# A change to a kernel

A Trainium2 kernel in raw Bass. Each change is traced through the code before it is run; then its result is given, and at the end why.

## The inputs

From the reference program:

~~~python
D_MODEL = 1024
BATCH = 1
SEQ = 512
DEPTH = 2
CHUNK = 64
Q_BLOCK = 128
PLE_DIM = 256
MIX_WIDTH = D_MODEL // 2
POOL_WINDOWS = (2, 4, 8, 16)
POOL_GROUPS = len(POOL_WINDOWS)
POOL_GROUP_DIM = MIX_WIDTH // POOL_GROUPS
CONV_WIDTH = 3
ATTN_HEADS = 4
ATTN_HEAD_DIM = MIX_WIDTH // (2 * ATTN_HEADS)
ATTN_V_DIM = 2 * ATTN_HEAD_DIM
ATTN_QK_WIDTH = ATTN_HEADS * 2 * ATTN_HEAD_DIM
ATTN_V_WIDTH = ATTN_HEADS * ATTN_V_DIM
N_BRANCHES = 3
D_IN = 4 * MIX_WIDTH + 2 * ATTN_QK_WIDTH + ATTN_V_WIDTH + N_BRANCHES * D_MODEL
D_FF = 4 * D_MODEL
EPS = 1e-6
NEG_INF = -1e30
DEPTH_2 = 1
ROPE_THETA = 500000.0
NEG = -1e30
MLA_HEADS = 8
MLA_NOPE = 64
MLA_ROPE = 32
MLA_QK = MLA_NOPE + MLA_ROPE
MLA_V = 64
MLA_Q_LORA = 768
MLA_KV_LORA = 256
NSA_HEADS = 8
NSA_KV_GROUPS = 2
NSA_REP = NSA_HEADS // NSA_KV_GROUPS
NSA_HEAD = 64
NSA_ROT = NSA_HEAD // 4
CMP_LEN = 32
CMP_STRIDE = 16
CMP_HIDDEN = 256
SEL_LEN = 64
SEL_TOP = 8
SEL_Q_BLOCK = 64
WINDOW = 256
N_NSA_BRANCH = 3
N_BRANCH = 2
def setup_inputs(seed=0):
    out = dict(first_inputs(seed))
    for name, value in second_inputs(seed + 1).items():
        if name != "x":
            out[name + "_2"] = value
    return out
def setup_inputs(seed=0):
    import zlib
    import numpy as np
    out = dict(_drawn_inputs(seed))
    spreads = {}
    factors = {'lam_q1': 6.374,
     'lam_q2': 4.282,
     'norm_ple_g': 3.674,
     'ada_b_2': 7.103,
     'norm1_gain_2': 8.0,
     'mla_q_a_gain_2': 8.0,
     'mla_w_q_b_2': 7.754,
     'mla_kv_a_gain_2': 22.473,
     'mla_q_gain_2': 8.0,
     'mla_k_gain_2': 8.0,
     'nsa_q_gain_2': 8.0,
     'nsa_kc_gain_2': 8.0,
     'nsa_ks_gain_2': 35.486,
     'nsa_kw_gain_2': 30.709,
     'cmp_pos_k_2': 8.0,
     'cmp_w1_k_2': 8.0,
     'cmp_w2_k_2': 8.0,
     'cmp_pos_v_2': 8.0,
     'cmp_w1_v_2': 4.433,
     'cmp_w2_v_2': 3.607,
     'norm2_gain_2': 8.0}
    for name, (base, spread) in spreads.items():
        noise = np.random.default_rng([zlib.crc32(name.encode()), seed]).standard_normal(out[name].shape)
        drawn = base * np.exp(spread * noise) if base else spread * noise
        out[name] = __import__('jax').numpy.asarray(drawn.astype(out[name].dtype))
    for name, factor in factors.items():
        out[name] = (out[name] * factor).astype(out[name].dtype)
    return out
~~~

## The kernel

This version passes the check below. Parts that the changes do not touch are left out, as marked.

~~~python
import math
from contextlib import ExitStack
import numpy as np
import concourse.bass as bass
from concourse import mybir
P = 128
S = 512
D = 1024
KT = D // P
DEPTH = 2
QB = S // P
UNIT = 2048
# ... lines 13 to 21 left out
def stages():
# ... lines 23 to 28 left out
    out += [("lora0", 1, 2), ("misc", 1, 1), ("lora1", 3, 2), ("mla_kv", 1, 8), ("mla_q0", 1, 0),
            ("mla_q1", 1, 0), ("mla_q2", 1, 4), ("gate_mla0", 1, 2), ("gate_mla1", 3, 2), ("nsa_c", 1, 2), ("nsa_q", 2, 2),
            ("nsa_kv", 2, 2), ("out_mla", 2, 4), ("gate_nsa0", 1, 2), ("gate_nsa1", 3, 2), ("out_nsa", 2, 4), ("w_out", 4, 2)]
# ... lines 32 to 35 left out
ALONG = {0: ("gate_b0", 0), 1: ("gate_b1", 0), DEPTH: ("gate_mla1", 2), DEPTH + 1: ("gate_nsa1", 2)}
def bank_table():
    banks, turns, seen = [], [], [0] * 8
    for name, units, tiles in stages():
        for i in range(units * tiles):
            b = i % {"gate_b0": 2, "gate_b1": 2, "gate_mla1": 1, "gate_nsa1": 1}.get(name, 4)
# ... lines 42 to 73 left out
def program(nc, weights, ada, c_row_d, vecs_d, consts_d, x_t, p_t, pool_w, cmp_w1, cmp_w2, positions, out):
    F32, F32R, I32 = mybir.dt.float32, mybir.dt.float32r, mybir.dt.int32
    ALU, ACT, AX = mybir.AluOpType, mybir.ActivationFunctionType, mybir.AxisListType
    ST, NU = stream_table()
# ... lines 78 to 81 left out
    with ctx:
# ... lines 83 to 85 left out
        w_hi = [sb(f"w_hi{i}", [P, UNIT], F32R) for i in range(2)]
        w_lo = [sb(f"w_lo{i}", [P, UNIT], F32R) for i in range(2)]
# ... lines 88 to 132 left out
        spread, spread_2 = qx[:, 2, :], qx[:, 3, :]
        r_mix, bias_mix = small[:, 20:24], stat[:, 56:60]
        r_kv, bias_q, bias_k = stat[:, 56:60], stat[:, 60:64], stat[:, 68:72]
        flat = psum.rearrange("p a n -> p (a n)")
        lora_part, ffn_part = (x.rearrange("p a n -> p (a n)") for x in (vt, qt))
        misc_part = lora_part[:, 512:]
        offset_parts = [lora_part, misc_part, ffn_part]
        offset_terms = [x[:, 0:cols] for x, cols in zip(offset_parts, (256, 56, 256))]
        c_row, c_tanh = (kt[:, 2 * i:2 * i + 2, :].rearrange("p a n -> p (a n)") for i in range(2))
        squares_of_heads = (pT[0], pT[1], T[2], T[3])
        sems = {}
        def sem(name):
            if name not in sems:
                sems[name] = ctx.enter_context(nc.semaphore(name))
            return sems[name]
        def V(name, k=0, r=slice(0, P)):
            at, _ = VT[name]
            return vecs[r, at + k:at + k + 1]
        def V_range(name):
            at, width = VT[name]
            return vecs[:, at:at + width]
        def windows(which):
            return pads[:, 2 * which:2 * which + 2, :].rearrange("p a n -> p (a n)")[:, 0:16 * 64]
        def first_layer(i):
            x = (merged[:, 0:4, :], merged[:, 4:8, :], kt[:, :, :], qx[:, :, :])[i]
            return x.rearrange("p a n -> p (a n)")
        def C(name, r=slice(0, P), lo=0, hi=None):
# ... lines 160 to 165 stand in the diff
            def __init__(self):
                self.n, self.open = {}, []
            def next(self, name):
                self.n[name] = self.n.get(name, 0) + 1
                value = self.n[name]
                for i, per, _ in self.open:
                    value = value + i * per[name]
                return sem(name), value
            def enter(self, i, per):
                self.open.append((i, per, dict(self.n)))
            def leave(self, turns):
                _, per, before = self.open.pop()
                for name in set(self.n) | set(per):
                    assert self.n.get(name, 0) - before.get(name, 0) == per.get(name, 0), name
# ... lines 180 to 185 stand in the diff
            return (sem("quarter_high"), k + 1) if k < 3 else (sem("hi_made"), 1)
        def quarter_low(k):
            return (sem("quarter_low"), k + 1) if k < 3 else (sem("lo_made"), 1)
        def tile_done(g, off4=0):
            return sem("tile_done"), g + 1 + 4 * off4
        def bank_free(g):
            return sem(f"bank_free{BANK[g]}")
        def evacuated(g, off4=0):
            return bank_free(g), TURN[g] + 1 + off4
        def bank(g):
            return ps[BANK[g]]
        def ada_index(l, down, ch, i):
            if l == 0:
                return 4 * ch + i + (2 if down else 0)
            return None if down else 2 * ch + i + 16
        def diff_steps():
            out = []
            for hd in range(4):
                for b in range(QB):
                    w = (b + 1) * P
                    out.append(dict(
                        kind="diff", w=w, masks=(),
                        sets=[(qt[64 * c:64 * c + 64, hd, b * P:(b + 1) * P],
                               kt[64 * c:64 * c + 64, hd, 0:w]) for c in range(2)],
                        values=[[vt[:, j, hd * P:(hd + 1) * P] for j in range(b + 1)]],
                        out=[ps[7][:, b * P:(b + 1) * P]], first=True, last=True,
# ... lines 212 to 274 left out
        def applied(which, s):
            done = [x for a in ATTENTION[:which] for x in a] + ATTENTION[which][:max(0, s + 1)]
            return sum(x["kind"] != "cmp" for x in done)
        MC = [sum(len(x["sets"]) for a in ATTENTION[:i] for x in a) for i in range(len(ATTENTION) + 1)]
        def pieces(which):
# ... lines 280 to 284 left out
            if which > DEPTH:
                share = ([0, 3, 3, 2, 0, 2, 1, 2] + [3, 3, 2, 1, 2, 0, 2] + [2, 2, 2, 0, 2, 1, 1] + [2, 2, 0, 3, 3, 2])
                every = [(i // tiles, i % tiles, k) for i in range(units * tiles) for k in range(KT)]
                assert len(share) == n and sum(share) == len(every)
# ... lines 289 to 319 left out
        def turns(which, s):
            return sum(1 if x["kind"] == "diff" else 2 for x in ATTENTION[which][:s])
        TURNS = [sum(turns(w, len(ATTENTION[w])) for w in range(i)) for i in range(len(ATTENTION) + 1)]
# ... lines 323 to 328 left out
        def over(x, n):
            return x.unsqueeze(2).to_broadcast([P, x.shape[1], n])
        def ss(i):
            return stat[:, 8 * (i % 2):8 * (i % 2) + 8]
        def std(i):
            return stat[:, 16 + 8 * (i % 2):24 + 8 * (i % 2)]
        def squares(i):
            return wide[:, i % 2, :]
        def normed(i):
            return wide[:, 2 + i % 2, :].rearrange("p (a n) -> p a n", a=8)
        def q_bank(t):
            return flat[:, 768 * t:768 * t + 768]
        def copies(x, n):
            return x.unsqueeze(1).to_broadcast([P, n, x.shape[-1]])
        block = ctx.enter_context(nc.Block())
        @block.sync
        def _(sp):
            def inc(x):
                return x[0], 16
            for k in range(KT):
                if k < 4:
                    at = slice(k * S, (k + 1) * S)
                    sp.dma_start(raw[0][:, at], weights[0][:, at]).then_inc(*inc(quarter_loaded(k)))
                if k < 2:
                    sp.dma_start(h[:, k, :], x_t[:, k, :]).then_inc(sem(f"h_loaded{k}"), 16)
                elif k % 2 == 0:
                    sp.dma_start(h[:, k:k + 2, :], x_t[:, k:k + 2, :]).then_inc(sem(f"h_loaded{k}"), 16)
# ... lines 356 to 362 stand in the diff
                if (b - a) % 2:
                    unit(a)
                    a += 1
                if a == b:
                    return
# ... lines 368 to 379 stand in the diff
                sp.dma_start(out[t], h[:, t, :]).then_inc(sem("stored"), 16)
            sp.wait_ge(sem("stored"), 16 * KT)
        @block.gpsimd
        def _(pool):
            c = Counts()
            def seq(ins):
                ins.then_inc(sem("pool_seq"), 1)
                pool.wait_ge(*c.next("pool_seq"))
            pos = merged[:, 0, 0:QB + 1]
            turn, ang, t0, t1, hi, lo = (merged[:, i, 0:120] for i in range(1, 7))
            posi = merged[:, 7, 0:QB + 1].bitcast(I32)
            pool.dma_start(posi, positions).then_inc(sem("pos_loaded"), 16)
            pool.wait_ge(sem("pos_loaded"), 16)
            pool.wait_ge(sem("consts_loaded"), 16)
            seq(pool.tensor_copy(pos, posi))
            def wrap(x, r, y):
                seq(pool.tensor_scalar(r, x, MAGIC, None, ALU.add))
                seq(pool.tensor_scalar(r, r, MAGIC, None, ALU.subtract))
                seq(pool.tensor_tensor(y, x, r, ALU.subtract))
            digits = 15915494309189533576888376337251436203445964574046 * 2 ** 80 // 10 ** 50
            parts = [float(digits >> (66 - 12 * k) & 4095) / 2.0 ** (14 + 12 * k) for k in range(5)]
            seq(pool.tensor_tensor(ang.rearrange("p (b n) -> p b n", n=24),
                                   pos.unsqueeze(2).to_broadcast([P, QB + 1, 24]),
                                   C("freq").unsqueeze(1).to_broadcast([P, QB + 1, 24]), ALU.mult))
            seq(pool.tensor_scalar(t0, ang, 4097.0, None, ALU.mult))
            seq(pool.tensor_tensor(t1, t0, ang, ALU.subtract))
            seq(pool.tensor_tensor(hi, t0, t1, ALU.subtract))
# ... lines 407 to 410 left out
                    seq(pool.tensor_scalar(t0, half, part, None, ALU.mult))
                    wrap(t0, t1, turn if first else t0)
                    if not first:
                        seq(pool.tensor_tensor(turn, turn, t0, ALU.add))
                    first = False
            for table, shift in ((0, 0.25), (1, 0.0)):
                dst = trig[:, table, :, :].rearrange("p b n -> p (b n)")
                seq(pool.tensor_scalar(t0, turn, shift, None, ALU.add))
                seq(pool.tensor_scalar(t1, t0, MAGIC, None, ALU.add))
                seq(pool.tensor_scalar(t1, t1, MAGIC, None, ALU.subtract))
                pool.tensor_tensor(dst, t0, t1, ALU.subtract).then_inc(sem("turns_made"), 1)
                pool.wait_ge(sem("turns_made"), table + 1)
            def offsets(i, shift):
                n, cols = OFFSETS[i], offset_terms[i].shape[-1]
                x = offset_parts[i][:, 0:KT * cols]
                w = x
                if i == 2:
                    pool.wait_ge(*loaded(n))
                    w = raw[n % 2][:, 0:KT * cols]
                else:
                    pool.dma_start(x, weights[n][:, 0:KT * cols]).then_inc(sem("offset_loaded"), 16)
                    pool.wait_ge(sem("offset_loaded"), 16 * i + 16)
                ins = pool.tensor_tensor(x.rearrange("p (k n) -> p k n", k=KT),
                                         w.rearrange("p (k n) -> p k n", k=KT),
                                         mod[:, shift:shift + KT].unsqueeze(2).to_broadcast([P, KT, cols]), ALU.mult)
                for m in (4, 2, 1):
# ... lines 437 to 446 stand in the diff
        @block.scalar
        def _(act):
            c = Counts()
            def split(n, g, off2=0, off4=0):
                if n >= NU:
                    return
                act.wait_ge(*loaded(n, off2))
                if n >= 2:
# ... lines 455 to 460 stand in the diff
            def run(name, tile, per=None, loop=False, first=0, last=None):
                n0, g0, units, tpu = ST[name]
                last = units if last is None else last
                def body(u, off2, off4):
                    n, g = n0 + u, g0 + u * tpu
                    split(n + 1, g, off2, off4)
                    for j in range(tpu):
                        tile(u * tpu + j, g + j, off4, 4 * off4 if not isinstance(off4, int) else 0)
                if not loop:
                    for u in range(first, last):
                        body(u, 0, 0)
                    return
                with act.Fori(0, units // 2) as i:
                    c.enter(i, per or {})
                    for u in range(2):
                        body(u, i, i * (tpu // 2))
                    c.leave(units // 2)
            norms = 0
            def square(k, *ready):
                act.wait_ge(*ready)
                if k >= 2:
                    act.wait_ge(sem("sq_added"), 7 * norms + max(1, k - 2))
                act.activation(pT[k % 2][:, :], h[:, k, :], ACT.Square).then_inc(sem("sq_made"), 1)
            def norm_std():
                nonlocal norms
                norms += 1
                act.wait_ge(*c.next("norm_summed"))
                act.activation(small[:, 16:20], ps[7][:, 0:QB], ACT.Sqrt, scale=1.0 / D, bias=C("eps"))\
                    .then_inc(sem("std_made"), 1)
            def norm_root():
# ... lines 491 to 493 left out
                act.activation(spread, ps[7][:, :], ACT.Sqrt, scale=1.0 / D, bias=C("eps")).then_inc(sem("r_spread"), 1)
            def gained(dst, k, gain, *ready):
                if ready:
                    act.wait_ge(*ready)
                act.activation(dst[:, k, :], h[:, k, :], ACT.Copy, scale=gain).then_inc(sem("xhi_made"), 1)
            def norm_high(shift, between, used=None):
                act.wait_ge(*c.next("norm_spread"))
                act.activation(spread, ps[7][:, :], ACT.Copy).then_inc(sem("r_spread"), 1)
# ... lines 502 to 508 left out
            def attention(which, between=None):
# ... lines 510 to 512 left out
                n0, g0, _, tpu = ST[along[0]] if along else (0, 0, 0, 0)
                def exps(s):
# ... lines 515 to 520 left out
                    for j in range(2):
                        m = 2 * s + j
                        for a in range(n):
                            at, k, t = slice(a * w, (a + 1) * w), maximum_at(which, s) + n * j + a, total_at(which, s) + n * j + a
                            ins = act.activation(probs(which, m)[:, at], score_bank(m)[:, at], ACT.Exp,
                                                 bias=small[:, k:k + 1], scale=1.0, accum_out=small[:, t:t + 1])
                        ins.then_inc(sem("exp_done"), 1)
                def copy(s, j, x):
# ... lines 529 to 536 left out
                    act.activation(dst, src, ACT.Copy).then_inc(sem("pT_made"), 1)
                def weigh(s):
# ... lines 539 to 542 left out
                    for a in range(n):
                        p, k = probs(which, 2 * s + 1)[:, a * w:(a + 1) * w], scale_at(s) + a
                        ins = act.activation(p, p, ACT.Copy, scale=small[:, k:k + 1])
# ... lines 546 to 552 left out
                for s in range(len(steps) + 2):
                    if s >= 2 and steps[s - 2]["closes"] and not diff:
                        act.wait_ge(sem("pv_done"), applied(which, s - 2))
                        act.activation(y_hi[:, steps[s - 2]["tile"], :], ps[7][:, :], ACT.Copy)\
                            .then_inc(sem("xhi_made"), 1)
                    if s < len(steps):
# ... lines 559 to 564 left out
                        for u, j, k in plan[s]:
                            if j == k == 0:
                                split(n0 + u + 1, g0 + u * tpu)
                            if k == KT - 1 and not diff:
                                to_gate(along[1] + tpu * u + j, g0 + tpu * u + j, 0, 0)
                    if diff and 1 <= s <= len(steps):
                        for u, j, k in plan[s - 1]:
                            if k == KT - 1:
                                to_gate_times(tpu * u + j, g0 + tpu * u + j)
            def to_gate(t, g, off4, to):
                act.wait_ge(*tile_done(g, off4))
                dst = gate[:, t, :] if isinstance(to, int) else gate[:, bass.ds(t + to, 1), :]
                src = bank(g)[:, :] if isinstance(to, int) else bank(g)[:, :].unsqueeze(1)
                act.activation(dst, src, ACT.Tanh, scale=0.5).then_inc(bank_free(g), 1)
            def to_gate_times(t, g):
                act.wait_ge(*evacuated(g))
                act.activation(gate[:, t, :], gate[:, t, :], ACT.Tanh, scale=0.5).then_inc(sem("gated"), 1)
            def run_tokens(name, tile, first=None, second=True, tiles=QB):
                n0, g0, units, _ = ST[name]
                for p in range(units // 2):
                    if n0 == p == 0:
                        act.wait_ge(*loaded(1))
                        for j, done in ((0, "half_high"), (1, "hi_made")):
                            at = slice(2 * S * j, 2 * S * (j + 1))
                            act.activation(w_hi[1][:, at], raw[1][:, at], ACT.Copy).then_inc(sem(done), 1)
                    elif p == 0 or second:
                        split(n0 + 2 * p + 1, g0 + 4 * p)
                    if p == 0 and first:
                        first()
                    if n0 + 2 * p + 2 < NU:
# ... lines 595 to 600 stand in the diff
                pass
            def merged_high(t, g, off4, to):
                x_high(a_hi[:, t, :], T[2 + t % 2][:, :], scale=0.5)
            def load_ada(k):
                if k is not None:
                    if not isinstance(k, int) or k:
                        act.wait_ge(sem("ada_acc"), k)
                    act.dma_start(ada_w[:, :], ada[k]).then_inc(sem("ada_loaded"), 16)
            act.dma_start(vecs[:, 0:KT], vecs_d[:, 0:KT]).then_inc(sem("gain_loaded"), 16)
            act.dma_start(vecs[:, KT:], vecs_d[:, KT:]).then_inc(sem("vecs_loaded"), 16)
            act.wait_ge(sem("stat_zeroed"), 1)
            act.activation(stat[:, 1:2], stat[:, 0:1], ACT.Copy)
            def quarter(k):
                at = slice(k * S, (k + 1) * S)
                act.wait_ge(*quarter_loaded(k))
                act.activation(w_hi[0][:, at], raw[0][:, at], ACT.Copy).then_inc(quarter_high(k)[0], 1)
            quarter(0)
            act.wait_ge(sem("gain_loaded"), 16)
            for k in range(KT):
                act.wait_ge(sem(f"h_loaded{k if k < 2 else k - k % 2}"), 16)
                gained(a_hi, k, V("mix0", k))
                if 0 < k < 4:
                    quarter(k)
            def first_sums():
                for k in range(KT):
                    square(k, sem("vecs_loaded"), 16)
                act.wait_ge(*c.next("lam_summed"))
                act.activation(small[:, 8:12], ps[6][:, 0:4], ACT.Exp).then_inc(sem("lam_exp"), 1)
                norm_std()
            for l in range(DEPTH):
                act.dma_start(wsmall[:, :], pool_w[l]).then_inc(sem("small_loaded"), 16)
                def turned(i):
# ... lines 633 to 635 left out
                    act.activation(dst, by_four(ps[6 + i % 2][:, :]), ACT.Copy, scale=gain)\
                        .then_inc(sem("qk_made"), 1)
                def qk(i, g):
# ... lines 639 to 641 left out
                    act.activation(std(i), ss(i), ACT.Sqrt, scale=1.0 / 64, bias=bias_mix[:, i % 4:i % 4 + 1])\
                        .then_inc(sem("hstd_made"), 1)
                    if i == 0:
                        act.wait_ge(*c.next("norm_spread"))
                        act.activation(spread, ps[7][:, :], ACT.Copy).then_inc(sem("r_spread"), 1)
# ... lines 647 to 651 left out
                def value(t, g):
                    act.wait_ge(*tile_done(g))
                    act.activation(vt[:, t, :], bank(g)[:, :], ACT.Copy, scale=r_mix[:, t:t + 1])\
# ... lines 655 to 663 left out
                def gate_and_mixed(t, g, off4, to):
                    to_gate_times(t, g)
                    for m in (t - 4, t - 3) if t in (4, 6) else ():
                        act.wait_ge(*c.next("mixed"))
                        act.activation(y_hi[:, m, :], ps[6 + m % 2][:, :], ACT.Copy, scale=V(f"pool_scale{l}", m))\
# ... lines 669 to 677 left out
                act.activation(stat[:, 16:32], stat[:, 0:16], ACT.Sqrt, scale=1.0 / P, bias=C("eps"))\
                    .then_inc(sem("hstd_made"), 1)
                def gate_and_head(t, g, off4, to):
                    to_gate_times(t, g)
                    for hd in (t - 4, t - 3) if t in (4, 6) else ():
                        act.wait_ge(*c.next("turned"))
                        act.activation(y_hi[:, hd, :], ps[6 + hd % 2][:, :], ACT.Copy, scale=scaled[:, l:l + 1])\
# ... lines 685 to 688 left out
                def next_tile(t, g, off4, to):
                    if t == 2:
                        act.wait_ge(sem("c_loaded"), 16 * (l + 1))
                        act.activation(c_tanh, c_row, ACT.Tanh, scale=0.5).then_inc(sem("c_tanh"), 1)
# ... lines 693 to 696 left out
                n0, g0, _, _ = ST[f"mlp{l}"]
                def up(ch):
                    for i in range(2):
                        load_ada(ada_index(l, False, ch, i))
                        for u in range(2):
                            split(n0 + u + 1, g0 + 2 * u, 4 * ch + i, 4 * ch + i)
                            if isinstance(ch, int) and ch == i == u == 0:
                                norm_root()
                            for j in range(2):
# ... lines 706 to 709 left out
                                act.activation(a_hi[:, t + 4 * i, :], T[2 + t % 2][:, :], ACT.Copy)\
                                    .then_inc(sem("xhi_made"), 1)
                def down(ch, i, squares=False):
                    load_ada(ada_index(l, True, ch, i))
                    for u in range(2):
                        split(n0 + 4 + u + 1, g0 + 8 + 2 * u, 4 * ch + i, 4 * ch + i)
# ... lines 716 to 728 left out
                if l == DEPTH - 1:
                    act.wait_ge(sem("turns_made"), 2)
                    act.activation(qx[:, 0, 0:240], qx[:, 0, 0:240], ACT.Sin, scale=6.283185)\
                        .then_inc(sem("tables_made"), 1)
                act.wait_ge(sem("p_loaded"), 16 * (l + 1))
                for t in range(2):
                    act.activation(y_hi[:, t, :], pads[:, 2 + t, 0:S], ACT.Copy).then_inc(sem("xhi_made"), 1)
# ... lines 736 to 738 left out
                def projected(t, g, off4, to):
# ... lines 740 to 742 left out
                    act.activation(proj[:, t, :], bank(g)[:, :], ACT.Copy).then_inc(bank_free(g), 1)
                run(f"ple_proj{l}", projected)
                def ple(t, g, off4, to):
                    act.wait_ge(*evacuated(g))
                    act.activation(T[t % 2][:, :], T[t % 2][:, :], ACT.Tanh, scale=0.5)\
# ... lines 748 to 764 left out
            for t in range(2):
                act.wait_ge(sem("latent"), t + 1)
                act.activation(pT[t][:, :], T[t][:, :], ACT.Square).then_inc(sem("squares_made"), 1)
                act.activation(f_hi[:, t, :], T[t][:, :], ACT.Copy, scale=V("kv_a", t)).then_inc(sem("xhi_made"), 1)
            def lora_in(t, g, off4, to):
# ... lines 770 to 772 left out
                act.activation(f_hi[:, t, :], bank(g)[:, :], ACT.Copy, scale=V("q_a", t - 2)).then_inc(sem("xhi_made"), 1)
                if t == 5:
                    act.wait_ge(sem("kv_summed"), 1)
                    act.activation(r_kv, ps[4][:, 0:QB], ACT.Sqrt, scale=1.0 / 256, bias=C("eps"))\
# ... lines 777 to 782 left out
            def evict_heads(i):
                at = slice(i % 4 * P, i % 4 * P + P)
                r = slice(0, MLA_D)
                for half in range(2):
# ... lines 787 to 795 left out
                    act.activation(dst, src, ACT.Copy, scale=V("mla_k", 0, r) if i < 4 else scaled[r, 4:5])\
                        .then_inc(sem("heads_made"), 1)
            def next_high(n):
                act.wait_ge(*loaded(n))
                act.wait_ge(*c.next("half_done"))
                act.activation(w_hi[n % 2][:, :], raw[n % 2][:, :], ACT.Copy).then_inc(sem("hi_made"), 1)
# ... lines 802 to 804 left out
            for t in range(QB):
                act.wait_ge(*tile_done(g + 2 * t))
                act.activation(squares(t)[:, 0:S], bank(g + 2 * t)[:, :], ACT.Square, scale=r_kv[:, t:t + 1])\
                    .then_inc(sem("squares_made"), 1)
                act.wait_ge(*tile_done(g + 2 * t + 1))
                act.activation(vt[:, t, :], bank(g + 2 * t + 1)[:, :], ACT.Copy, scale=r_kv[:, t:t + 1])\
                    .then_inc(bank_free(g + 2 * t + 1), 1)
                act.wait_ge(*c.next("ss_made"))
                act.activation(std(t), ss(t), ACT.Sqrt, scale=1.0 / MLA_D, bias=bias_k[:, t:t + 1])\
# ... lines 814 to 824 left out
            for t in range(QB):
# ... lines 826 to 830 left out
                act.activation(std(t), ss(t), ACT.Sqrt, scale=1.0 / MLA_D, bias=bias_q[:, t:t + 1])\
# ... lines 832 to 835 left out
            def first_gates(i):
# ... lines 837 to 839 left out
                if i == 0:
                    evict_heads(7)
                    act.activation(gt[:, :, :], misc_t[:, :, 0:24], ACT.Tanh, scale=0.5).then_inc(sem("g_tanh"), 1)
# ... lines 843 to 846 left out
            def turned(i):
                act.wait_ge(*c.next("turned"))
                at, bk = slice(i % 4 * P, i % 4 * P + P), by_four(ps[6 + i % 2][:, :])
                if i < 4:
                    act.activation(qt[:, :, at], bk, ACT.Copy, scale=scaled[:, 5:6]).then_inc(sem("qk_made"), 1)
                else:
                    act.activation(kt[:, 0, at], bk[:, 0, :], ACT.Copy, scale=V("nsa_ks"))
                    act.activation(kt[:, 1, at], bk[:, 1, :], ACT.Copy, scale=V("nsa_kw")).then_inc(sem("qk_made"), 1)
            def nsa_block(i, g):
# ... lines 856 to 859 left out
                if i >= 4:
                    act.activation(vt[:, i - 4, 0:256], bank(g)[:, 256:512], ACT.Copy)
                act.wait_ge(*c.next("ss_made"))
                act.activation(std(i)[:, 0:n], ss(i)[:, 0:n], ACT.Sqrt, scale=1.0 / 64, bias=C("eps"))\
# ... lines 864 to 868 left out
            act.activation(pT[0][:, 0:256], ps[4][:, 0:256], ACT.Tanh, scale=0.5).then_inc(sem("hid_tanh"), 1)
            r = slice(0, CMP_W)
            def compressed():
# ... lines 872 to 875 left out
                act.activation(kt[r, 2, 256:384], ps[5][r, 0:P], ACT.Copy).then_inc(sem("vc_made"), 1)
                act.wait_ge(sem("kc_summed"), 1)
                act.activation(std(0)[r, 0:2], ss(0)[r, 0:2], ACT.Sqrt, scale=1.0 / 64, bias=C("eps", r))\
# ... lines 879 to 883 left out
            act.activation(kt[:, 2, P:P + CMP_W], ps[4][:, 0:CMP_W], ACT.Copy, scale=V("nsa_kc"))\
# ... lines 885 to 901 left out
            act.wait_ge(sem("first_gate"), 1)
            act.activation(T[1][:, :], T[0][:, :], ACT.Tanh, scale=0.5).then_inc(sem("ff_tanh"), 1)
            x_high(f_hi[:, 0, :], T[2][:, :])
            for ch, tiles in enumerate(CHUNKS_2):
                base = 0 if ch else 2
                def up(t, g, off4, to, base=base):
                    if t % 2 == 0:
                        act.wait_ge(*tile_done(g, off4))
                        act.activation(T[0][:, :], bank(g)[:, :], ACT.Tanh, scale=0.5)\
                            .then_inc(sem("ff_tanh"), 1)
                    else:
                        u = t // 2
                        x_high(f_hi[:, u + base, :] if isinstance(to, int) else
                               f_hi[:, bass.ds(u + 2 * off4 + base, 1), :],
                               T[2][:, :] if isinstance(to, int) else T[2][:, :].unsqueeze(1))
                if ch == 0:
                    for j in range(2):
                        up(j, ST["ffn_next"][1] + j, 0, 0, 1)
                run(f"ffn_up{ch}", up, loop=True, per={"value_made": 2})
                run(f"ffn_down{ch}", nothing)
        @block.vector
        def _(dve):
            c = Counts()
            def seq(ins, tile=None):
                if tile is not None:
                    dve.wait_ge(*evacuated(tile))
                    return
# ... lines 929 to 935 stand in the diff
                    dve.wait_ge(sem("offset_terms"), 3)
                w = slice(0, width(n))
                dve.tensor_tensor(w_lo[n % 2][:, w], raw[n % 2][:, w], w_hi[n % 2][:, w].bitcast(F32), ALU.subtract)\
                    .then_inc(sem("lo_made"), 1)
            def x_low(dst, src, hi, tile=None):
                dve.wait_ge(*c.next("xhi_made"))
                ins = dve.tensor_tensor(dst, src, hi.bitcast(F32), ALU.subtract)
                if tile is None:
                    x_done(ins)
                else:
                    ins.then_inc(bank_free(tile[0]), 1)
                    dve.wait_ge(*evacuated(*tile))
            def x_done(ins):
                ins.then_inc(sem("x_made"), 1)
                dve.wait_ge(*c.next("x_made"))
            def run(name, tile, per=None, loop=False):
                n0, g0, units, tpu = ST[name]
                def body(u, off2, off4):
                    n, g = n0 + u, g0 + u * tpu
                    split(n + 1, off2)
                    for j in range(tpu):
                        tile(u * tpu + j, g + j, off4, 4 * off4 if not isinstance(off4, int) else 0)
                if not loop:
                    for u in range(units):
                        body(u, 0, 0)
                    return
# ... lines 962 to 966 left out
            def run_tokens(name, tile, first=None):
                n0, g0, units, _ = ST[name]
                for p in range(units // 2):
                    if n0 == p == 0:
                        for j, high, done in ((0, (sem("half_high"), 1), "half_low"), (1, (sem("hi_made"), 2), "lo_made")):
                            at = slice(2 * S * j, 2 * S * (j + 1))
                            dve.wait_ge(*high)
                            dve.tensor_tensor(w_lo[1][:, at], raw[1][:, at], w_hi[1][:, at].bitcast(F32),
                                              ALU.subtract).then_inc(sem(done), 1)
                    else:
                        split(n0 + 2 * p + 1)
                    if p == 0 and first:
                        first()
                    split(n0 + 2 * p + 2)
                    for t in range(QB):
                        tile(4 * p + t, g0 + 4 * p + t)
            def at(tensor, t, to):
                return tensor[:, t, :] if isinstance(to, int) else tensor[:, bass.ds(t + to, 1), :]
            def like(x, to):
                return x if isinstance(to, int) else x.unsqueeze(1)
# ... lines 987 to 1022 left out
            def norm(gains, shift, second=None):
# ... lines 1024 to 1034 left out
                def low(k):
                    dve.wait_ge(*c.next("xhi_made"))
                    x_done(dve.scalar_tensor_tensor(a_lo[:, k, :], T[2 + k % 2][:, :], mod[:, shift + k:shift + k + 1],
                                                    a_hi[:, k, :].bitcast(F32), ALU.add, ALU.subtract))
                value(0)
                for k in range(KT):
# ... lines 1041 to 1044 left out
                    low(k)
# ... lines 1046 to 1056 left out
            def attention(which, between=None):
# ... lines 1058 to 1135 left out
                n0, g0, _, tpu = ST[ALONG[which][0]] if which in ALONG else (0, 0, 0, 0)
# ... lines 1137 to 1145 left out
                for s in range(len(steps) + 2):
# ... lines 1147 to 1161 left out
                    for u, j, k in plan[s - 1] if 1 <= s <= len(steps) else ():
                        if j == k == 0:
                            split(n0 + u + 1)
# ... lines 1165 to 1198 left out
            def ada_unit(k):
# ... lines 1200 to 1206 left out
                both = slice(2 * k, 2 * k + 2) if isinstance(k, int) else bass.ds(2 * k, 2)
                bias = slice(at0 + 2 * k, at0 + 2 * k + 2) if isinstance(k, int) else bass.ds(2 * k + at0, 2)
# ... lines 1209 to 1226 left out
            def add_h_times(col):
                def tile(t, g, off4, to):
                    dve.wait_ge(*tile_done(g, off4))
                    s = mod[:, col + t:col + t + 1] if isinstance(to, int) else mod[:, bass.ds(col + t + to, 1)]
# ... lines 1231 to 1260 left out
            def quarter(k):
                cols = slice(k * S, (k + 1) * S)
                dve.wait_ge(*quarter_high(k))
                dve.tensor_tensor(w_lo[0][:, cols], raw[0][:, cols], w_hi[0][:, cols].bitcast(F32), ALU.subtract)\
# ... lines 1265 to 1290 left out
            for l in range(DEPTH):
# ... lines 1292 to 1389 left out
                n0, g0, _, _ = ST[f"mlp{l}"]
                def up(ch):
                    for i in range(2):
                        for u in range(2):
                            split(n0 + u + 1, 4 * ch + i)
                            if isinstance(ch, int) and ch == i == u == 0:
# ... lines 1396 to 1416 left out
                def down(ch, i, squares=False):
                    for u in range(2):
                        split(n0 + 4 + u + 1, 4 * ch + i)
# ... lines 1420 to 1638 left out
            gates_ready = lambda: dve.wait_ge(*evacuated(ST["gate_mla1"][1] + 5))
            run("out_mla", add_merged(True, False))
            attention(DEPTH + 1, lambda: split(ST["gate_nsa0"][0] + 1))
            g_nsa = ST["gate_nsa1"][1]
# ... lines 1643 to 1661 left out
            for ch, tiles in enumerate(CHUNKS_2):
                base = 0 if ch else 2
                def up(t, g, off4, to, base=base):
# ... lines 1665 to 1669 left out
                    else:
# ... lines 1671 to 1674 left out
                        if isinstance(to, int):
                            x_low(f_lo[:, u + base, :], T[2][:, :], f_hi[:, u + base, :], tile=(g, off4))
                        else:
                            dst = bass.ds(u + 2 * off4 + base, 1)
                            x_low(f_lo[:, dst, :], T[2][:, :].unsqueeze(1), f_hi[:, dst, :],
                                  tile=(g, off4))
                if ch == 0:
                    for j in range(2):
                        up(j, ST["ffn_next"][1] + j, 0, 0, 1)
                run(f"ffn_up{ch}", up, loop=True, per={"ff_tanh": 2, "xhi_made": 2})
                run(f"ffn_down{ch}", add_h_times(40))
        @block.tensor
        def _(pe):
            c = Counts()
            def products(dst, n, g, off4, pairs, inputs=None):
                if TURN[g] > 0 or not isinstance(off4, int):
                    pe.wait_ge(bank_free(g), TURN[g] + off4)
                total = 3 * len(pairs)
                done = 0
                for k, (a, b) in enumerate(pairs):
                    if inputs is not None:
                        pe.wait_ge(*inputs[k])
                    for i, j in ((0, 0), (0, 1), (1, 0)):
                        ins = pe.matmul(dst, a[i], b[j], start=done == 0, stop=done == total - 1)
                        done += 1
                ins.then_inc(sem("tile_done"), 1)
# ... lines 1701 to 1707 stand in the diff
                if inputs is not None and (count <= 2 or inputs[0] is None):
                    for pair in ((0, 1), (2, 3)):
                        pair = [j for j in pair if j < count]
                        for j in pair:
                            if TURN[g + j] > 0 or not isinstance(off4, int):
                                pe.wait_ge(bank_free(g + j), TURN[g + j] + off4)
                        for k in range(kts) if pair else ():
                            if inputs[k] and pair[0] == 0:
                                pe.wait_ge(*inputs[k])
                            for j in pair:
                                a = weight(n, k * cols + j * P, k * cols + j * P + m)
                                for p, q in ((0, 0), (0, 1), (1, 0)):
                                    ins = pe.matmul(bank(g + j)[0:m, :], a[p], x[q][:, k0 + k, :],
                                                    start=k == 0 and (p, q) == (0, 0),
                                                    stop=k == kts - 1 and (p, q) == (1, 0))
                                if k == kts - 1:
                                    ins.then_inc(sem("tile_done"), 1)
                            if between:
                                between(k)
                    return
                for j in range(count):
                    if before:
                        before(j)
                    pairs = [(weight(n, k * cols + j * P, k * cols + j * P + m),
                              (x[0][:, k0 + k, :], x[1][:, k0 + k, :])) for k in range(kts)]
                    products(bank(g + j)[0:m, :], n, g + j, off4, pairs, inputs if j == 0 else None)
            def token_tile(n, g, x, half, t, inputs=None):
                for k in range(4):
                    if n == 1 and t == 0 and k % 2 == 0:
                        pe.wait_ge(*((sem("half_low"), 1) if k == 0 else (sem("lo_made"), 2)))
# ... lines 1738 to 1749 left out
            def run_tokens(name, x, inputs=None, after=None, halfway=None, between=None, first=None, opens=None,
                           tiles=QB):
                n0, g0, units, _ = ST[name]
                for p in range(units // 2):
                    for half in range(2):
                        n = n0 + 2 * p + half
# ... lines 1756 to 1776 left out
            def run(name, x, kts, cols, loop=False, after=None, tiles=None, inputs=None, before=None):
                n0, g0, units, tpu = ST[name]
                if not loop:
                    for u in range(units):
                        unit(n0 + u, g0 + u * tpu, x, kts, cols, tiles=tiles, before=before,
# ... lines 1782 to 1785 left out
                with pe.Fori(0, units // 2) as i:
                    for u in range(2):
                        unit(n0 + u, g0 + u * tpu, x, kts, cols, i, i * (tpu // 2),
# ... lines 1789 to 1828 left out
            def attention(which, between=None):
# ... lines 1830 to 1892 left out
                n0, g0, _, tpu = ST[ALONG[which][0]] if which in ALONG else (0, 0, 0, 0)
                def piece(u, j, k):
                    n, g = n0 + u, g0 + tpu * u + j
# ... lines 1896 to 1945 left out
            for l in range(DEPTH):
# ... lines 1947 to 1998 left out
                n0, g0, _, _ = ST[f"mlp{l}"]
                def up(ch):
                    for i in range(2):
                        for u in range(2):
                            first = isinstance(ch, int) and ch == u == i == 0
                            unit(n0 + u, g0 + 2 * u, Fx, 8, 256, 4 * ch + i, 4 * ch + i,
                                 inputs=x_tiles if first else None, between=norm_within if first else None)
                def down(ch, i):
                    hidden = [(sem("hidden"), 32 * l + k + 1 + 8 * ch) for k in range(KT)]
                    for u in range(2):
                        unit(n0 + 4 + u, g0 + 8 + 2 * u, A, 8, 256, 4 * ch + i, 4 * ch + i,
# ... lines 2010 to 2034 left out
            unit(n, g, A, 8, 256, inputs=coming(8), between=beside_latent)
# ... lines 2036 to 2175 left out
            unit(n, g, Y, 4, 512, before=turn_keys)
            unit(n + 1, g + tpu, Y, 4, 512)
# ... lines 2178 to 2201 left out
            unit(*ST["ffn_first"][0:2], Fx, 8, 256, inputs=coming(8), between=beside_first)
            run("ffn_next", A, 8, 256, inputs=coming(8))
            first_hidden = [c.next("x_made"), evacuated(ST["ffn_next"][1] + 1)]
            for ch, tiles in enumerate(CHUNKS_2):
                run(f"ffn_up{ch}", A, 8, 256, loop=True)
# ... lines 2207 to 2223 left out
def lay_out(a):
# ... lines 2225 to 2274 left out
    weights = np.concatenate(units, 0)
# ... lines 2276 to 2311 left out
    return dict(
        weights=weights, ada=ada, c_row=c_row, vecs=vecs, cmp_w1=cmp1, cmp_w2=w2,
# ... lines 2314 to 2338 left out
def kernel(**inputs):
# ... lines 2340 to 2348 left out
    program(nc, d["weights"], d["ada"], d["c_row"], d["vecs"], d["consts"], d["x_t"], d["p_t"],
# ... lines 2350 to 2352 left out
~~~

## The check

Each version is built for the chip and then run in the instruction-level simulator with its race detector on. The run must end, and the outputs must be finite and agree with the reference within bounds. A version can fail by a data race, a semaphore race, a deadlock, NaN or inf, wrong values, a read of memory that it has not written, or a refusal by the build. The simulator fills memory that was never written with NaN and refuses most reads of bytes that still belong to an earlier tile. The race detector takes semaphore waits and drains, with what follows from them, as order. Queue order serves between TensorE's matmuls and transposes, except in the row-tile case below; on another engine it does not order a compute instruction's write after an earlier compute instruction's read, whatever the distance. It also counts as data races, when nothing orders them, two engines on one PSUM bank and 32-partition quadrant, reads included; two matmuls from different row tiles of one tiling mode into one bank and quadrant; and two Pool instructions in which different Q7 cores both read or both write the same 16 partitions, the cores being counted from each operand's start partition. A wait on an engine's compute instruction covers its earlier compute instructions. Most reads of SBUF or PSUM bytes last written under another tensor's name are refused, padding included.

## Change 1, to the kernel above

~~~diff
--- before.py
+++ after.py
@@ -160,6 +160,8 @@
             at, width = CT[name]
             return consts[r, at + lo:at + (width if hi is None else hi)]
         OFFSETS = [ST[name][0] for name in ("lora0", "misc", "ffn_first")]
+        ADDED = [n for name in ("gate_b0", "gate_b1", "gate_mla1", "gate_nsa1")
+                 for n in range(ST[name][0], ST[name][0] + ST[name][2])]
         def width(n):
             return KT * 56 if n == OFFSETS[1] else UNIT
         class Counts:
@@ -180,6 +182,14 @@
                     self.n[name] = before.get(name, 0) + turns * per.get(name, 0)
         def loaded(n, off2=0):
             return sem(f"loaded{n % 2}"), 16 * (n // 2 + 1) + 16 * off2
+        def low_made(n, off2=0):
+            if n in ADDED and isinstance(off2, int):
+                return sem("lo_added"), 16 * ADDED.index(n) + 16
+            return sem("lo_made"), n + 1 - sum(m < n for m in ADDED) + 2 * off2
+        def raw_read(n, off2=0):
+            if n in ADDED and isinstance(off2, int):
+                return sem("neg_made"), ADDED.index(n) + 1
+            return low_made(n, off2)
         def quarter_loaded(k):
             return (sem(f"quarter_loaded{k}"), 16) if k < 3 else loaded(0)
         def quarter_high(k):
@@ -356,7 +366,7 @@
             sp.dma_start(raw[1][:, :], weights[1]).then_inc(sem("loaded1"), 16)
             sp.dma_start(consts[:, :], consts_d).then_inc(sem("consts_loaded"), 16)
             def unit(n, off2=0):
-                sp.wait_ge(sem("lo_made"), n - 1 + 2 * off2)
+                sp.wait_ge(*raw_read(n - 2, off2))
                 src = weights[n] if isinstance(off2, int) else weights[n + 2 * off2]
                 sp.dma_start(raw[n % 2][:, :], src).then_inc(*inc(loaded(n)))
             def loop(a, b):
@@ -368,12 +378,19 @@
                 with sp.Fori(0, (b - a) // 2) as i:
                     for s in range(2):
                         unit(a + s, i)
+            def stretch(a, b):
+                for n in ADDED[::1]:
+                    if a <= n + 2 < b:
+                        loop(a, n + 2)
+                        unit(n + 2)
+                        a = n + 3
+                loop(a, b)
             middle = ST["gate_mla1"][0] + 2
-            loop(2, middle)
+            stretch(2, middle)
             sp.wait_ge(*tile_done(ST["mla_q2"][1] + QB - 1))
             for i in range(2):
                 sp.dma_start(first_layer(i), cmp_w1[i]).then_inc(sem("cmp_loaded"), 16)
-            loop(middle, NU)
+            stretch(middle, NU)
             g_last = ST["ffn_down2"][1]
             for t in range(KT):
                 sp.wait_ge(*evacuated(g_last + t))
@@ -437,10 +454,18 @@
                     seq(ins)
                     ins = pool.tensor_tensor(x[:, 0:m * cols], x[:, 0:m * cols], x[:, m * cols:2 * m * cols], ALU.add)
                 ins.then_inc(sem("offset_terms"), 1)
+            def low(name):
+                for n in range(ST[name][0], ST[name][0] + ST[name][2]):
+                    pool.wait_ge(sem("neg_made"), ADDED.index(n) + 1)
+                    pool.dma_start(w_lo[n % 2][:, :], weights[n], accum_op=ALU.add).then_inc(sem("lo_added"), 16)
+            low("gate_b0")
+            low("gate_b1")
             pool.wait_ge(sem("ada_acc"), KT // 2)
             pool.wait_ge(*tile_done(ST[f"mlp{DEPTH - 1}"][1] + KT))
             offsets(0, 0)
             offsets(1, 0)
+            low("gate_mla1")
+            low("gate_nsa1")
             pool.wait_ge(sem("ada_acc"), 24)
             pool.wait_ge(*tile_done(ST["out_nsa"][1]))
             offsets(2, 24)
@@ -455,6 +480,14 @@
                     act.wait_ge(*tile_done(g - 1, off4))
                 w = slice(0, width(n))
                 act.activation(w_hi[n % 2][:, w], raw[n % 2][:, w], ACT.Copy).then_inc(sem("hi_made"), 1)
+                if isinstance(off2, int):
+                    negative(n)
+            def negative(n):
+                if n not in ADDED:
+                    return
+                act.wait_ge(sem("hi_made"), n + 1)
+                act.activation(w_lo[n % 2][:, :], w_hi[n % 2][:, :].bitcast(F32), ACT.Copy, scale=-1.0)\
+                    .then_inc(sem("neg_made"), 1)
             def x_high(dst, src, **kw):
                 act.wait_ge(*c.next("value_made"))
                 act.activation(dst, src, kw.pop("func", ACT.Copy), **kw).then_inc(sem("xhi_made"), 1)
@@ -595,6 +628,7 @@
                         act.wait_ge(*loaded(n0 + 2 * p + 2))
                         act.wait_ge(*c.next("half_done"))
                         act.activation(w_hi[n0 % 2][:, :], raw[n0 % 2][:, :], ACT.Copy).then_inc(sem("hi_made"), 1)
+                        negative(n0 + 2 * p + 2)
                     for t in range(tiles):
                         tile(4 * p + t, g0 + 4 * p + t)
             def nothing(t, g, off4, to):
@@ -929,7 +963,7 @@
                 ins.then_inc(sem("dve_seq"), 1)
                 dve.wait_ge(*c.next("dve_seq"))
             def split(n, off2=0):
-                if n >= NU:
+                if n >= NU or n in ADDED and isinstance(off2, int):
                     return
                 dve.wait_ge(sem("hi_made"), n + 1 + 2 * off2)
                 if isinstance(off2, int) and n == OFFSETS[2]:
@@ -1701,7 +1735,7 @@
             def weight(n, lo, hi):
                 return w_hi[n % 2][:, lo:hi], w_lo[n % 2][:, lo:hi]
             def ready(n, off2=0):
-                pe.wait_ge(sem("lo_made"), n + 1 + 2 * off2)
+                pe.wait_ge(*low_made(n, off2))
             def unit(n, g, x, kts, cols, off2=0, off4=0, m=P, tiles=None, k0=0, inputs=None, before=None, between=None):
                 ready(n, off2)
                 count = cols // P if tiles is None else tiles
~~~

### Trace

1. The hunks in order.
- `ADDED` lists the units of gate_b0, gate_b1, gate_mla1 and gate_nsa1.
- `low_made` and `raw_read` map a unit to `lo_added`, `neg_made` or `lo_made`.
- SP's `unit` waits on `raw_read(n - 2, off2)` before refilling `raw[n % 2]`.
- `stretch` splits SP's loops so that loads following an added unit are static.
- Pool gains `low(name)`: a wait on `neg_made`, then an accumulating DMA from `weights[n]` into `w_lo[n % 2]`, with `lo_added` += 16.
- ACT gains `negative(n)`, which writes -w_hi into `w_lo` and increments `neg_made`. It is called from `split` and `run_tokens`.
- DVE's `split` skips added units.
- PE's `ready` waits on `low_made`.

2. Arithmetic. The old `w_lo` was `raw - w_hi`. The new one is -w_hi plus the same weights from DRAM, so the value is the same. Gate units are full width, since `width(n)` is narrower only for `OFFSETS[1]`, and both operands cover [P, 2048]. The bytes are first written by ACT under the name `w_lo`, and the DMA waits on `neg_made`, so the accumulate does not read stale contents.

3. Operand legality. ACT reads and writes SBUF with a scale of -1.0, which is legal. The accumulating DMA into an F32R tile is issued from Pool. The Trainium skill's page on DMA gives both accumulate and cast to SWDGE, which is Pool's path. `raw` is used beside `w_hi.bitcast(F32)`, so the DRAM side appears to be F32. Nothing printed refuses the pair.

4. SP counts. For n = 2, `raw_read(0)` gives `lo_made` >= 1, equal to the old n - 1. After k added units the target drops by k, and DVE skips exactly those k increments. In `stretch`, an added n makes load n + 2 static, while `loop(a, n + 2)` holds only loads whose n - 2 is not added. For consecutive added units, a = n + 3 equals the next n + 2, so `loop(a, a)` returns at once. At `middle` = gate_mla1 + 2, the first added unit gives n + 2 = middle, which falls in the second `stretch`. The counts hold.

5. Could SP overwrite `raw` too early? For an added unit only the `w_hi` copy reads `raw`. `negative` waits on `hi_made` >= n + 1 before it increments `neg_made`. The DMA reads DRAM rather than `raw`. This closes.

6. Does a symbolic loop prefetch an added unit, so that DVE and ACT disagree? gate_mla1 follows gate_mla0, and gate_nsa1 follows gate_nsa0. DVE prefetches the latter with `split(ST["gate_nsa0"][0] + 1)`, a static call. The gate_b stages run with attention, through `split(n0 + u + 1, g0 + u * tpu)`, also static. The mlp calls use n0 + u + 1 and n0 + 4 + u + 1, static bases inside mlp. The stages just before gate_b0 and gate_b1 are left out. The printed calls agree.

7. Could ACT overwrite `w_lo` while PE still reads unit n - 2? `split` waits on `tile_done(g - 1, off4)`, the last tile of n - 2, before the `w_hi` copy, and `negative` follows. In `run_tokens`, `half_done` stands in the same place. The earlier DMA into that slot was awaited by PE through `lo_added`. This closes.

8. Pool order. Pool runs the gate_b0 and gate_b1 lows, then offsets 0 and 1 behind mlp1, then the gate_mla1 and gate_nsa1 lows, then offsets 2 behind out_nsa. The printed stage list puts lora0, misc, gate_mla1, gate_nsa1 and out_nsa in that order. No cycle shows.

9. `lo_added`. Every accumulating DMA increments this one semaphore by 16, whatever the parity of n. PE waits on `16 * ADDED.index(n) + 16`. Can two such DMAs be in flight together? Take gate_mla1, three units A, A+1, A+2 with two tiles each, with base index q in `ADDED`. The low of A may be in flight, and PE waits for 16q + 16.

10. What must hold before Pool issues the low of A+1? `neg_made` must reach q + 2. That follows ACT's `split(A + 1, g0)`, whose printed conditions are `loaded(A + 1)` and `tile_done(g0 - 1)`. The latter is the last tile of the unit before A, so it does not show PE passing its wait for A. `loaded(A + 1)` follows SP's wait on `raw_read(A - 1)`, an earlier unit. Pool's own loop waits only on `neg_made`, never on `lo_added`.

11. A middle trip. `split(A + 2, g0 + 2)` waits on `tile_done(g0 + 1)`, the last tile of A. PE has passed the wait for A but not the one for A+1, whose target is 16q + 32. The low of A+2 can be issued while A+1's increments are still landing. On the last trip the prefetched unit is not added, so no third pair forms in this stage. With more units in a stage the pattern repeats.

12. Do attention's own waits order it? ACT reaches the split in step s beside the first piece of unit u. Lines 559 to 564 and PE's step body are left out, so an indirect order through the scores or transposes is not shown. The printed `to_gate` wait covers finished tiles, which precede the new unit's first piece.

13. Does one Pool queue order the two DMAs? The Trainium skill's DMA page says that sixteen engines finish independently, that nothing orders DMAs across them, and that two DMAs in flight sharing a semaphore can satisfy the first one's wait with the second one's early increments. So 16q + 16 can be met with part of A's low unlanded. The raw loads avoid this with `loaded{n % 2}`, since n and n + 2 are separated by `raw_read`. `lo_added` has no such split.

14. Weighing. Values, slot reuse, counts and Pool order close on the printed lines. The shared `lo_added` does not: consecutive added units may both have DMAs in flight, and PE's wait can be met by different increments. A data race on `w_lo` would follow from the same cause, but the semaphore wait is met first. Only hidden attention waits could close it. The forecast is a semaphore race on `lo_added`.

Verdict before the run: it fails with a semaphore race (chance of passing: 33 in 100).

### Result

The version failed with a semaphore race.

~~~text
SemaphoreRace: Pool (I-382) increments semaphore 123:lo_added from 16 to 32 and is not ordered after PE (I-7879)'s wait for it >= 16, which can be met by Pool (I-380) (incremented it to 16) and also by this update: on hardware the wait may pass after either.
~~~

## Trying a fix

Steps 9 to 13 found this: Pool's I-382, the second accumulating DMA, raises `lo_added` from 16 to 32 unordered against PE's I-7879 waiting for 16 from I-380. `low` must await each DMA before issuing another, covering all four calls without relying on left-out lines.

~~~diff
--- before.py
+++ after.py
@@ -459,4 +459,5 @@
                     pool.wait_ge(sem("neg_made"), ADDED.index(n) + 1)
                     pool.dma_start(w_lo[n % 2][:, :], weights[n], accum_op=ALU.add).then_inc(sem("lo_added"), 16)
+                    pool.wait_ge(*low_made(n))
             low("gate_b0")
             low("gate_b1")
~~~

Each increment of `lo_added` now follows a Pool wait for the full count of the previous DMA, so it is ordered after every increment that PE's earlier wait counted. The new wait depends only on a DMA already issued, so it closes no cycle. What remains is a fault hidden behind the first, in a left-out wait or in the accumulated float32r values; a pass is likely. Chance of passing: 82 in 100.

The patched version passed the check.

The run confirms that the added Pool wait cures the race; the patched version was not run on a chip. It adds more order than needed: consecutive accumulating DMAs can no longer overlap, and Pool also waits after the last one of each `low`. "must await each DMA" is too strong, since a semaphore per `w_lo` slot in `low_made` and `low`, with its counts kept per slot, should also serve. "Each increment" leaves out the first, which has no predecessor.

## Why change 1 failed

An increment that a wait did not count is safe if it is ordered after that wait, or after the increments that the wait counted; the failing version gave neither order. This is the check's reading of semaphore waits. Before the change DVE made every `w_lo` and raised `lo_made` from its own instructions in turn, so a later increment always followed the counted ones.

A chip could be harmed too: the Trainium skill's DMA page says sixteen engines finish independently, and a shared semaphore's wait can pass on a later DMA's early increments while earlier data is stale. PE could then read an incomplete `w_lo` (not run).

The trace in hindsight. Steps 9 to 13 decided it. Step 7 is false where it closes: "The earlier DMA into that slot was awaited by PE through `lo_added`. This closes." In the failing version that wait can pass on the neighbour's increments, as step 13 itself finds. Step 14 repeats the error where it counts slot reuse among what closes. The traced pair was in gate_mla1; the reported one is the first. Step 12 rested on left-out attention lines, step 6 partly on left-out stages; the result settles step 12's doubt for the reported pair, as no hidden wait orders it. The data race on `w_lo` named in step 14 shares this cause, and the patched version lacks it.

To carry over. When a change gives a series of DMAs one completion semaphore, check for each wait on it that every DMA which the wait does not count is issued only after the consumer has passed that wait or after the DMAs that it counts have landed, else give the buffers in flight separate semaphores.
